# A change to a kernel

A Trainium2 kernel in raw Bass. Each change is traced through the code before it is run; then its result is given, and at the end why.

## The inputs

From the reference program:

~~~python
D_MODEL = 1024
BATCH = 1
SEQ = 128
DEPTH = 2
DEC_BATCH = 1
DEC_SEQ = 256
PAST_LEN = 128
GRID_W = 64
ROPE_BASE = 10000.0
EPS = 1e-6
Q_BLOCK = 128
N_ATTN = (DEPTH + 1) // 2
N_SSD = DEPTH // 2
A_HEADS = 4
A_DQK = 64
A_DV = 2 * A_DQK
A_QK_W = A_HEADS * 2 * A_DQK
A_V_W = A_HEADS * A_DV
B_HEADS = 4
B_NOPE = 128
B_ROPE = 64
B_DQK = B_NOPE + B_ROPE
B_DV = 128
B_Q_LORA = 384
B_KV_LORA = 256
ATTN_SPLITS = (A_QK_W, 2 * A_QK_W, 2 * A_QK_W + A_V_W, 2 * A_QK_W + A_V_W + B_Q_LORA,
               2 * A_QK_W + A_V_W + B_Q_LORA + B_KV_LORA)
ATTN_IN = 2 * A_QK_W + A_V_W + B_Q_LORA + B_KV_LORA + B_ROPE
ATTN_OUT = A_HEADS * A_DV + B_HEADS * B_DV
SSD_DI = 2 * D_MODEL
SSD_P = 64
SSD_H = SSD_DI // SSD_P
SSD_N = 128
SSD_G = 4
SSD_CONV = 3
SSD_CHUNK = 128
SSD_CONV_DIM = SSD_DI + 2 * SSD_G * SSD_N
SSD_IN = SSD_DI + SSD_CONV_DIM + 2 * SSD_H
SSD_SPLITS = (SSD_DI, SSD_DI + SSD_CONV_DIM)
XBC_SPLITS = (SSD_DI, SSD_DI + SSD_G * SSD_N)
N_EXPERTS = 16
TOP_K = 2
~~~

The reference program's inputs, by name, type and shape:

~~~text
x_prompt: float32 [1, 128, 1024]
x_sample: float32 [1, 256, 1024]
cache_a_k: float32 [1, 1, 128, 4, 2, 64]
cache_a_v: float32 [1, 1, 128, 4, 128]
cache_b_ckv: float32 [1, 1, 128, 256]
cache_b_krope: float32 [1, 1, 128, 64]
state_ssd: float32 [1, 1, 2, 32, 64, 128]
c: float32 [1, 1024]
c_ctx: float32 [1024]
mod_w: float32 [2, 1024, 6144]
mod_b: float32 [2, 6144]
norm1_g: float32 [2, 1024]
norm2_g: float32 [2, 1024]
attn_w_in: float32 [1, 1024, 2240]
a_qk_g: float32 [1, 2, 64]
a_lambda: float32 [1, 4, 64]
a_sub_g: float32 [1, 128]
b_qa_g: float32 [1, 384]
b_wq_up: float32 [1, 384, 768]
b_kva_g: float32 [1, 256]
b_wkv_up: float32 [1, 256, 1024]
b_qk_g: float32 [1, 2, 192]
attn_w_out: float32 [1, 1024, 1024]
ssd_w_in: float32 [1, 1024, 5184]
ssd_conv_w: float32 [1, 3, 3072]
ssd_conv_b: float32 [1, 3072]
ssd_dt_bias: float32 [1, 2, 32]
ssd_a_log: float32 [1, 2, 32]
ssd_d: float32 [1, 32]
ssd_norm_g: float32 [1, 2048]
ssd_w_out: float32 [1, 2048, 1024]
router_w: float32 [1024, 16]
router_bias: float32 [16]
moe_w_in: float32 [2, 16, 1024, 512]
moe_w_out: float32 [2, 16, 256, 1024]
shared_w_in: float32 [2, 1024, 512]
shared_w_out: float32 [2, 256, 1024]
~~~

## The kernel

This version passes the check below. Parts that the changes do not touch are left out, as marked.

~~~python
from contextlib import ExitStack
import numpy as np
import concourse.bass as bass
from concourse import mybir
F32 = mybir.dt.float32
F32R = mybir.dt.float32r
ALU = mybir.AluOpType
ACT = mybir.ActivationFunctionType
AX = mybir.AxisListType
P = 128
D = 1024
KC = D // P
NPROMPT = 128
NLAT = 256
NTOK = NPROMPT + NLAT
TILES = NTOK // P
# ... lines 17 to 33 left out
SSD_G = 4
XCH = 16
PIECE = 2048
RAW = 3
SPL = 3
JOB_BANKS = 6
CORE_BANKS = 5
O_BANK = 5
MOD_BANK = 7
# ... lines 43 to 49 stand in the diff
TURN_BANK = 6
MOD_SETS = 6 * D // PIECE
MOD_PIECES = KC
MOD_GROUPS = PIECE // 512
MOD_W = 2 * PIECE // P
D_EXP = 256
PER_GRP = NEXP // NGRP
# ... lines 57 to 61 left out
UNIT = PIECE // 2
UP_PARTS, DOWN_PARTS = KC * 2 * D_EXP // UNIT, 2 * D // UNIT
def expert_order():
    def up(i):
        return [f"u{i}_{part}" for part in range(UP_PARTS)]
    def down(i):
        return [f"d{i}_{part}" for part in range(DOWN_PARTS)]
# ... lines 69 to 71 left out
SLOTS = 2 * RAW
# ... lines 73 to 113 left out
def plan_jobs():
# ... lines 115 to 118 left out
    for u in range(len(UNITS) + 2):
        if u < len(UNITS):
            names += [f"S{u}_0", f"S{u}_1"] if UNITS[u][0] == "A" else [f"S{u}_0"]
        if turned_at(u) is not None:
            names.append(f"turn{turned_at(u)}")
        if u >= 2:
            names.append(f"W{u - 2}")
        if 0 <= u - SUM_AT < HEADS:
            names.append(f"N_o{u - SUM_AT}")
# ... lines 128 to 134 left out
    def moe(layer):
        tok = numbered(f"tok{layer}_", 2 * TILES)
        shu = numbered(f"shu{layer}_", 4)
        add([f"norm{2 * layer + 1}", f"router{layer}"] + tok[:2] + [f"scores{layer}"] + tok[2:] +
            shu[:1] + [f"rank{layer}"] + shu[1:2] + [f"first{layer}"] + shu[2:3] + [f"place{layer}"] + shu[3:] +
            numbered(f"shd{layer}_", KC))
        add(numbered(f"comb{layer}_", KC))
# ... lines 142 to 145 left out
    def turned(hg):
        return ([f"bt{hg // 2}", f"cb{hg // 2}"] if hg % 2 == 0 else []) + [f"xt{hg}_0", f"xt{hg}_1"]
    def states(hg):
        return [f"st{hg}_0", f"st{hg}_1"]
    add(turned(0) + [f"z{XCH - 2}", f"z{XCH - 1}"] + states(0))
    for hg in range(2 * SSD_G):
        more = hg + 1 < 2 * SSD_G
        add([f"y{hg}_0"] + (turned(hg + 1) if more else []) + [f"y{hg}_1", f"y{hg}_2"] +
            (states(hg + 1) if more else []))
    add(numbered("N_y", SSD_G) + numbered("so", KC))
# ... lines 156 to 159 left out
    for n in range(at):
        b = turn % (CORE_BANKS if n in core else JOB_BANKS)
        where.append((b, uses[b]))
# ... lines 163 to 165 left out
JOB, BANK_OF = plan_jobs()
def plan_stream():
    last = {}
    stream = [("mod", (0, 0, m)) for m in range(RAW)]
# ... lines 170 to 173 left out
    for i, (kind, name, job) in enumerate(early):
        stream.append((kind, name))
        if 0 <= i - 2 < LATE_EARLY:
            stream.append(("mod", (0, 1, i - 2)))
        last[name] = JOB[job]
    stream += [("mod", (0, 1, i)) for i in range(LATE_EARLY, MOD_PIECES)]
    for i in range(4):
        stream.append(("split", f"wo{i}"))
# ... lines 182 to 189 left out
    for name, job in ssd:
        stream.append(("split", name))
# ... lines 192 to 194 left out
STREAM, LAST_JOB, LOOP_AT = plan_stream()
SPLITS = [name for kind, name in STREAM if kind == "split"]
SPLIT_NO = {name: i for i, name in enumerate(SPLITS)}
AT = {name: i for i, (kind, name) in enumerate(STREAM)}
CORE_MODS = [piece for pieces in PIECES_AT for piece in pieces]
CORE_SLOTS = (0, 3, 1, 4, 2, 5)
FIRST_MODS = [(0, 0, m) for m in range(RAW, MOD_PIECES)]
FIRST_SLOTS = (0, 3, 1, 4, 2)
# ... lines 203 to 209 stand in the diff
        if i < len(FIRST_SLOTS):
            slot = FIRST_SLOTS[i]
        else:
# ... lines 213 to 224 left out
def build(nc, inp, out):
    ctx = ExitStack()
    with ctx:
        base = 16512
        class Map:
            def __init__(self, at, end=229344):
                self.at, self.end = at, end
            def put(self, name, shape, dt=F32):
                t = nc.alloc_sbuf_tensor_at(name, [P] + shape, dt, offset=self.at)
# ... lines 234 to 237 left out
        raw = m.put("raw", [RAW, PIECE])
        whi = m.put("whi", [SPL, PIECE], F32R)
        wlo = m.put("wlo", [SPL, PIECE], F32R)
        modw = nc.alloc_sbuf_tensor_at("modw", [P, MOD_SLOTS, PIECE], F32, offset=base + RAW * PIECE * 4)
# ... lines 242 to 288 left out
        shared = nc.alloc_sbuf_tensor_at("shared", [P, 3, PIECE], F32, offset=low)
        raw_more = nc.alloc_sbuf_tensor_at("raw_more", [P, RAW, PIECE], F32, offset=low)
# ... lines 291 to 298 left out
        h_blk = nc.alloc_sbuf_tensor_at("h_blk", [P, MAX_BLOCKS * D], F32, offset=h_at)
        y_tok = nc.alloc_sbuf_tensor_at("y_tok", [P, TILES * D], F32, offset=h_at)
# ... lines 301 to 331 left out
        dts_at = mz.at
        dts = mz.put("dts", [8, TILES * 64])
# ... lines 334 to 340 left out
        s1a = mk.put("s1a", [512])
        s1b = nc.alloc_sbuf_tensor_at("s1b", [P, 512], F32, offset=dts_at + TILES * 64 * 4)
        s1 = (s1a, s1b)
# ... lines 344 to 350 stand in the diff
        xtok = mh.put("xtok", [2, TILES, 256])
        btok = mh.put("btok", [TILES, P])
        dskip.append(mh.put("dskip3", [P]))
# ... lines 354 to 357 left out
        def sq_slot(phase, kc):
            return kc if kc < SQS else kc - SQS + phase % 2
        def sq_base(phase):
# ... lines 361 to 367 stand in the diff
        y_dram = [nc.dram_tensor(f"y_rows{layer}", [MAX_BLOCKS * P, D], F32).ap() for layer in range(DEPTH)]
        def sem(name):
            return ctx.enter_context(nc.semaphore(name))
        raw_in = [sem(f"raw_in{i}") for i in range(RAW)]
        mod_in = [sem(f"mod_in{i}") for i in range(MOD_SLOTS)]
        hi_done, lo_done, mod_used = sem("hi_done"), sem("lo_done"), sem("mod_used")
        jobs_done = sem("jobs_done")
        bank_taken = [sem(f"bank_taken{i}") for i in range(JOB_BANKS)]
        tables_in, x_in, katt_in, cache_in, kssd_in = (
            sem("tables_in"), sem("x_in"), sem("katt_in"), sem("cache_in"), sem("kssd_in"))
        silc_ready = sem("silc_ready")
        vec_in, first_low, first_pool = sem("vec_in"), sem("first_low"), sem("first_pool")
        modrow_ready, mod_turned, mod_ready = sem("modrow_ready"), sem("mod_turned"), sem("mod_ready")
        cos_done = sem("cos_done")
        xr_ready, shared_in = sem("xr_ready"), [sem(f"shared_in{i}") for i in range(3)]
        sq_ready, sq_used, h_ready, hhi_ready, hlo_ready = (
            sem("sq_ready"), sem("sq_used"), sem("h_ready"), sem("hhi_ready"), sem("hlo_ready"))
        dve_step = sem("dve_step")
        lam_in, first_by_dve, lam_exp = sem("lam_in"), sem("first_by_dve"), sem("lam_exp")
        asq_ready, rms_ready, roped = sem("asq_ready"), sem("rms_ready"), sem("roped")
        nmax_ready, w_ready = sem("nmax_ready"), sem("w_ready")
        o_done, o_taken, osq_ready, o_normed, ohi_ready, olo_ready = (
            sem("o_done"), sem("o_taken"), sem("osq_ready"), sem("o_normed"), sem("ohi_ready"), sem("olo_ready"))
        groups_ready, place_ready, kmoe_in, gain_ready = (
            sem("groups_ready"), sem("place_ready"), sem("kmoe_in"), sem("gain_ready"))
        class LoopSems:
            def __init__(self, layer):
                def own(name):
                    return sem(f"{name}_{layer}")
                self.e_in = [own(f"e_in{i}") for i in range(RAW_SLOTS)]
                self.e_lo = own("e_lo")
                self.e_used = own("e_used")
                self.e_hi = own("e_hi")
                self.next_in = own("next_in")
                self.perm_done, self.blk_hi_ready, self.blk_lo_ready = (
                    own("perm_done"), own("blk_hi_ready"), own("blk_lo_ready"))
                self.gate_ready, self.silu_ready, self.hid_ready = (
                    own("gate_ready"), own("silu_ready"), own("hid_ready"))
                self.turned, self.ht_hi_ready, self.ht_lo_ready = (
                    own("turned"), own("ht_hi_ready"), own("ht_lo_ready"))
                self.y_ready, self.y_out = own("y_ready"), own("y_out")
        loop_sems = [LoopSems(layer) for layer in range(DEPTH)]
        rows_out, tok_out, lists_ready, h0_in, h_in, pool_step = (
            sem("rows_out"), sem("tok_out"), sem("lists_ready"), sem("h0_in"), sem("h_in"), sem("pool_step"))
        y_in = sem("y_in")
# ... lines 413 to 417 left out
        dt_by_dve, dt_by_act, dt_ready, acs_out, rowb_in = (
            sem("dt_by_dve"), sem("dt_by_act"), sem("dt_ready"), sem("acs_out"),
            [sem(f"rowb_in{i}") for i in range(ROWS)])
        pads_ready, conv_ready, conv_out = sem("pads_ready"), sem("conv_ready"), sem("conv_out")
# ... lines 422 to 433 stand in the diff
        def k(name, i=0, n=None):
            a, b = KONST[name]
            return kon[:, a + i:(a + i + n if n else b)]
# ... lines 437 to 445 left out
        def finished(eng, job):
            eng.wait_ge(jobs_done, job + 1)
        def taken(eng, job):
            b, before = BANK_OF[job]
            eng.wait_ge(bank_taken[b], before + 1)
# ... lines 451 to 453 left out
        def raw_unit(j):
            slot = j % RAW_SLOTS
            return unit(raw if slot < SLOTS else raw_more, slot)
        def bk(job):
            return bank[BANK_OF[job][0]]
        def took(ins, job):
            ins.then_inc(bank_taken[BANK_OF[job][0]], 1)
        def piece(t, name):
            return t[:, SPLIT_NO[name] % SPL, :]
        block = ctx.enter_context(nc.Block())
        @block.sync
        def _(sp):
            def load(pos):
                if pos >= RAW:
                    kind, name = STREAM[pos - RAW]
                    if kind == "mod":
                        sp.wait_ge(mod_used, MOD_NO[name] + 1)
                    elif kind == "split":
                        sp.wait_ge(lo_done, SPLIT_NO[name] + 1)
                    else:
                        finished(sp, LAST_JOB[name])
                sp.dma_start(raw[:, pos % RAW, :], inp["stream"][pos]).then_inc(raw_in[pos % RAW], 16)
            def moe(layer):
# ... lines 477 to 480 left out
                for t in range(TILES):
                    for i in (2 * t, 2 * t + 1):
                        taken(sp, JOB[f"tok{layer}_{i}"])
                    sp.dma_start(h_dram[layer][t * P:(t + 1) * P, :], h_tok[:, t, :]).then_inc(tok_out, 16)
                sp.wait_ge(groups_ready, layer + 1)
                sp.wait_ge(lo_done, SPLIT_NO["sow7" if layer else "wo3"] + 1)
                sp.sem_inc(ls.e_lo, RAW_SLOTS)
                count = block_count(sp)
                with sp.Fori(0, count) as it:
                    grp = sp.value_load(blk_grp[0:1, bass.ds(it, 1)], min_val=0, max_val=NGRP - 1)
                    for j in range(GRP_UNITS):
                        if j == GRP_UNITS // 2:
# ... lines 493 to 496 left out
                            sp.dma_start(h_next[:, :].unsqueeze(1), h_blk3[:, bass.ds(following, 1), :]).then_inc(ls.next_in, 16)
                        if j == SLOTS + 2:
                            finished(sp, JOB[f"shu{layer}_1"])
# ... lines 500 to 507 left out
            for pos in range(RAW):
                load(pos)
# ... lines 510 to 512 left out
            for pos in range(RAW, AT["wo0"]):
                load(pos)
            for i, name in enumerate(CORE_MODS):
# ... lines 516 to 522 left out
                if i == len(CORE_MODS) - WO_KEPT:
                    for pos in range(AT["wo0"], AT["wo0"] + RAW):
                        load(pos)
                sp.dma_start(modw[:, slot, :], inp["wide_mods"][len(FIRST_MODS) + i]).then_inc(mod_in[slot], 16)
            for pos in range(AT["wo0"] + RAW, LOOP_AT[0]):
                load(pos)
            moe(0)
            for pos in range(LOOP_AT[0], AT["sow3"]):
                load(pos)
            def fetch_rows(n):
                hg, t = n // TILES, n % TILES
                for dr in range(2):
                    r = dr * 32 + 4 * hg
                    sp.dma_start(rowb[:, n % ROWS, dr, :].rearrange("p (h l) -> p h l", h=4),
                                 acs_dram[r:r + 4, t * P:(t + 1) * P].partition_broadcast(P)).then_inc(
                        rowb_in[n % ROWS], 16)
            def fetch_state(hg):
                if hg >= 2:
                    finished(sp, JOB[f"y{hg - 2}_2"])
# ... lines 542 to 549 left out
            for n in range(TILES * 2 * SSD_G):
                hg, t = divmod(n, TILES)
                if n >= 2:
                    finished(sp, JOB[f"y{(n - 2) // TILES}_{(n - 2) % TILES}"])
                if n + 2 < TILES * 2 * SSD_G:
                    fetch_rows(n + 2)
                if t == 1:
                    taken(sp, JOB[f"st{hg}_0"])
                    for dr in range(2):
                        sp.dma_start(out["new_s"][:, dr, hg * 256:(hg + 1) * 256],
                                     pf[:, dr * 256:(dr + 1) * 256]).then_inc(pf_out, 16)
                    if hg + 1 < 2 * SSD_G:
# ... lines 562 to 567 stand in the diff
            for kc in range(KC):
                taken(sp, JOB[f"comb1_{kc}"])
                sp.dma_start(out["yT"][:, kc, :], x[:, kc, :]).then_inc(stores, 16)
            sp.wait_ge(stores, 16 * (KC + 4))
        @block.gpsimd
        def _(pool):
            def low_step(q, i):
                w = slice(i * PIECE // LOW_STEPS, (i + 1) * PIECE // LOW_STEPS)
                pos = AT[SPLITS[q]]
                if i == 0:
                    pool.wait_ge(hi_done, q + 1)
                ins = pool.tensor_tensor(wlo[:, q % SPL, w], raw[:, pos % RAW, w], whi[:, q % SPL, w].bitcast(F32),
                                         ALU.subtract)
                if i == LOW_STEPS - 1:
                    ins.then_inc(lo_done, 1)
# ... lines 583 to 604 left out
            pos0 = AT["bqc01"]
            pool.wait_ge(raw_in[pos0 % RAW], 16 * (pos0 // RAW + 1))
            pool.wait_ge(mod_used, 5)
            pool.tensor_copy(whi[:, 0, UNIT:], raw[:, pos0 % RAW, UNIT:]).then_inc(first_pool, 1)
# ... lines 609 to 611 left out
            for i in range(2):
                part = slice(UNIT + 512 * i, UNIT + 512 * (i + 1))
                ins = pool.tensor_tensor(wlo[:, 0, part], raw[:, pos0 % RAW, part], whi[:, 0, part].bitcast(F32),
                                         ALU.subtract)
            ins.then_inc(lo_done, 1)
            pool.wait_ge(hlo_ready, KC)
            def low_to(name):
                while nlow[0] <= SPLIT_NO[name]:
# ... lines 620 to 627 left out
            cos2 = ka("cos").unsqueeze(1).to_broadcast([P, 2, NLAT])
# ... lines 629 to 642 left out
            pool.wait_ge(lo_done, SPLIT_NO["wo1"])
            nlow[0] = SPLIT_NO["wo1"]
            low_to("wo3")
            moe(0)
            low_to("sow0")
            taken(pool, JOB[f"comb0_{KC - 1}"])
            fill_results(1)
            wdt3 = dts[:, 4, :].rearrange("p (t d) -> p t d", t=TILES)
            def weighted_x(hg, half):
                if half == 0:
                    taken(pool, JOB[f"xt{hg}_1"])
                    if hg:
                        finished(pool, JOB[f"st{hg - 1}_1"])
                for i, (t, dr) in enumerate(((0, 0), (0, 1), (1, 0), (2, 1))):
                    h = dr * 32 + 4 * hg
                    if i // 2 == half:
                        pool.tensor_tensor(
# ... lines 660 to 670 stand in the diff
                    for dr in range(2):
                        i = (hg * 2 + t - 1) * 2 + dr
                        pool.wait_ge(row_exp, i + 1)
                        e4 = rowb[:, n % ROWS, dr, :].rearrange("p (h l) -> p h l", h=4)
                        pool.tensor_tensor(
                            e4, e4, bc[:, 4 + hg // 2, t * P:(t + 1) * P].unsqueeze(1).to_broadcast([P, 4, P]),
                            ALU.mult).then_inc(ce_ready, 1)
# ... lines 678 to 683 stand in the diff
                    low_step(SPLIT_NO["sow2"], hg - LOW_STEPS)
            nlow[0] = SPLIT_NO["sow3"]
            for c in range(XCH):
                pool.wait_ge(yhi_ready, c + 1)
                pool.tensor_tensor(ylo[:, c, :], xf[:, c, :], yhi[:, c, :].bitcast(F32),
                                   ALU.subtract).then_inc(ylo_ready, 1)
            pool.wait_ge(lo_done, SPLIT_NO["sow4"])
            nlow[0] = SPLIT_NO["sow4"]
# ... lines 692 to 694 left out
        def _(act):
            def split(q):
                pos = AT[SPLITS[q]]
                act.wait_ge(raw_in[pos % RAW], 16 * (pos // RAW + 1))
# ... lines 699 to 702 left out
                act.copy(whi[:, q % SPL, :], raw[:, pos % RAW, :]).then_inc(hi_done, 1)
            nsplit = [1]
            def split_to(name):
                while nsplit[0] <= SPLIT_NO[name]:
                    split(nsplit[0])
                    nsplit[0] += 1
            def mod_rows(s):
# ... lines 710 to 714 left out
                act.copy(modrow[:, :], bank[MOD_BANK][:, :]).then_inc(modrow_ready, 1)
# ... lines 716 to 719 left out
            def inverse_root(dst, n, w, feats):
                finished(act, n)
                act.activation(dst, bk(n)[:, 0:w], ACT.Ln, bias=k("eps"), scale=1.0 / feats).then_inc(log_done, 1)
                logs[0] += 1
                act.wait_ge(log_done, logs[0])
                took(act.activation(dst, dst, ACT.Exp, scale=-0.5), n)
# ... lines 726 to 734 left out
            def norm_affine(phase, kc):
# ... lines 736 to 738 left out
                for cls, (a, e) in enumerate(CLASSES):
                    ins = act.activation(hn[:, kc, a:e], hn[:, kc, a:e], ACT.Identity,
                                         bias=modcol(layer, 3 * which, kc, cls),
                                         scale=gain[:, phase, 2 * kc + cls:2 * kc + cls + 1])
# ... lines 743 to 764 left out
            for kc in range(KC):
                if kc >= SQS:
                    act.wait_ge(sq_used, kc - SQS + 1)
                if kc == SQS:
                    act.wait_ge(first_by_dve, 3)
                    act.activation(lam[:, 2:4], lam[:, 0:2], ACT.Exp).then_inc(lam_exp, 1)
# ... lines 771 to 775 left out
            act.wait_ge(raw_in[pos0 % RAW], 16 * (pos0 // RAW + 1))
            act.copy(whi[:, 0, 0:UNIT], raw[:, pos0 % RAW, 0:UNIT]).then_inc(hi_done, 1)
# ... lines 778 to 845 left out
            for u in range(len(UNITS) + 2):
                if u < len(UNITS):
# ... lines 848 to 852 left out
                    for i in range(2 if kind == "A" else 1):
                        job = JOB[f"S{u}_{i}"]
                        took(act.activation(e_sb[:, u % 2, i, 0:nk], bk(job)[:, 0:nk], ACT.Exp,
                                            bias=stat[:, u % 2, i:i + 1], scale=1.0,
# ... lines 857 to 859 left out
                if u >= 2:
# ... lines 861 to 866 left out
                    if (u - 2) % TILES == 1 and e >= 1:
# ... lines 868 to 870 left out
                        act.copy(o_sb[:, e - 1, :], bank[O_BANK + (e - 1) % 2][:, 0:NTOK]).then_inc(o_taken, 1)
# ... lines 872 to 882 left out
                if 0 <= u - WO_HI_AT < LOW_STEPS:
                    q, i = SPLIT_NO["wo0"], u - WO_HI_AT
                    if i == 0:
                        act.wait_ge(raw_in[AT["wo0"] % RAW], 16 * (AT["wo0"] // RAW + 1))
# ... lines 887 to 898 left out
            act.copy(hhi[:, h, :], bank[O_BANK + h % 2][:, 0:NTOK]).then_inc(ohi_ready, 1)
            nsplit[0] = SPLIT_NO["wo1"]
            def moe(layer, x_jobs):
# ... lines 902 to 923 left out
                def blk_part(it, base=PERM_BANK):
                    act.wait_ge(ls.perm_done, it * 2 + 2)
                    act.copy(blk_hi[:, 0:4, :], bank[base][:, :].rearrange("p (k f) -> p k f", k=4))
                    act.copy(blk_hi[:, 4:8, :], bank[base + 1][:, :].rearrange("p (k f) -> p k f", k=4)).then_inc(
# ... lines 928 to 932 left out
                def silu(it, i):
                    j = EXPERT_ORDER.index(f"u{i}_{UP_PARTS - 1}")
                    act.wait_ge(ls.e_used, it * GRP_UNITS + (j + 1 + SLOTS))
                    act.activation(sg_e[:, i % 2, :], bank[U_BANK + i % 2][:, 0:D_EXP], ACT.Silu).then_inc(
# ... lines 937 to 941 left out
                def result_out(it):
                    act.wait_ge(ls.e_used, it * GRP_UNITS + (GRP_UNITS + SLOTS))
                    act.wait_ge(ls.y_out, it * 16 + 16)
                    for half in range(2):
                        act.copy(y_sb[:, half * 512:(half + 1) * 512], bank[Y_BANK + half][:, :]).then_inc(ls.y_ready, 1)
                    act.wait_ge(ls.y_ready, it * 2 + 2)
# ... lines 948 to 1001 left out
            act.activation(dts[:, 7, 0:64], v("a_log"), ACT.Exp).then_inc(dt_by_act, 1)
# ... lines 1003 to 1009 left out
            def conv_silu(i, dst, c):
                act.wait_ge(conv_ready, i + 1)
                bias = v("conv_b", c, 1)
                act.activation(dst[:, 0:NPROMPT], ct[:, i % 2, 0:NPROMPT], ACT.Silu, bias=bias)
                act.activation(dst[:, NPROMPT:NTOK], ct[:, i % 2, NPROMPT + 1:NTOK + 1], ACT.Silu,
                               bias=bias).then_inc(conv_out, 1)
# ... lines 1016 to 1023 left out
            act.wait_ge(dt_by_dve, 1)
            act.activation(dts[:, 2, :], dts[:, 1, :], ACT.Exp, scale=-1.0).then_inc(dt_by_act, 1)
            act.wait_ge(dt_by_dve, 2)
            act.activation(dts[:, 5, :], dts[:, 3, :], ACT.Ln).then_inc(dt_by_act, 1)
# ... lines 1028 to 1034 left out
            act.activation(dts[:, 6, :], bk(n)[:, 192:384], ACT.Exp)
            took(act.copy(dts[:, 5, :], bk(n)[:, 0:192]), n)
            n = JOB["cs1"]
            finished(act, n)
            took(act.activation(dts[:, 3, :], bk(n)[:, 0:192], ACT.Exp), n)
            conv_step(4)
            conv_step(5)
            split_to("xsw0")
            n = JOB["csT"]
            finished(act, n)
# ... lines 1045 to 1052 stand in the diff
                split_to(f"xsw{i + 1}" if i < 7 else "zw0")
                conv_step(8 + 2 * i)
                conv_step(9 + 2 * i)
            conv_step(24)
# ... lines 1057 to 1060 left out
            for i in range(7):
                split_to(f"zw{i + 1}" if i < 6 else "sow0")
                gate_out(2 * i)
                gate_out(2 * i + 1)
            split_to("sow1")
            def turned_out(hg):
                if hg % 2 == 0:
                    n = JOB[f"bt{hg // 2}"]
# ... lines 1069 to 1075 stand in the diff
            def skip_weights(hg):
                if hg >= 2:
                    finished(act, JOB[f"y{hg - 2}_2"])
                for c in range(2):
                    act.activation(dskip[hg % 2 * 2 + c][:, :], k("ident"), ACT.Copy,
                                   scale=v("ssd_d", 2 * hg + c, 1)).then_inc(dskip_ready, 1)
            def third_high(i):
                q = SPLIT_NO["sow2"]
                if i == 0:
                    act.wait_ge(raw_in[AT["sow2"] % RAW], 16 * (AT["sow2"] // RAW + 1))
                w = slice(i * PIECE // LOW_STEPS, (i + 1) * PIECE // LOW_STEPS)
# ... lines 1087 to 1113 stand in the diff
                    if t == 0:
                        if hg:
                            act.wait_ge(pf_out, 32 * hg)
                        out_of(f"st{hg}_0", (pf[:, :], bk(JOB[f"st{hg}_0"])[:, 0:512]))
                    if t == 1 and hg + 1 < 2 * SSD_G:
# ... lines 1119 to 1122 left out
            nsplit[0] = SPLIT_NO["sow3"]
            act.wait_ge(y_ready, 2 * SSD_G * TILES)
# ... lines 1125 to 1130 left out
            for g in range(SSD_G):
# ... lines 1132 to 1134 left out
                if g + 1 < SSD_G:
# ... lines 1136 to 1141 left out
            act.wait_ge(pf_out, 32 * 2 * SSD_G)
            moe(1, JOB["so0"])
        @block.vector
        def _(dve):
            steps = [0]
            def step(ins):
                ins.then_inc(dve_step, 1)
                steps[0] += 1
            def settle():
                dve.wait_ge(dve_step, steps[0])
            def add_mod(layer, s):
                in_core = (layer, s) in CORE_SETS
                job = JOB[f"turn{CORE_SETS.index((layer, s))}"] if in_core else None
                from_bank = bk(job) if in_core else bank[TURN_BANK]
# ... lines 1156 to 1186 left out
            def norm(phase):
                if phase == 0:
                    dve.wait_ge(hi_done, 1)
                    dve.tensor_tensor(wlo[:, 0, 0:UNIT], raw[:, AT["bqc01"] % RAW, 0:UNIT],
                                      whi[:, 0, 0:UNIT].bitcast(F32), ALU.subtract).then_inc(first_low, 1)
                for kc in range(KC + AHEAD):
                    if kc < KC and phase:
                        scaled_x(kc)
                    if kc >= AHEAD:
                        d = kc - AHEAD
                        if d % 2:
                            dve.wait_ge(h_ready, KC * phase + d + 1)
                            step(dve.tensor_copy(hhi[:, d, :], hn[:, d, :]))
# ... lines 1200 to 1202 left out
                        dve.tensor_tensor(hlo[:, d, :], hn[:, d, :], hhi[:, d, :].bitcast(F32),
                                          ALU.subtract).then_inc(hlo_ready, 1)
# ... lines 1205 to 1324 left out
            def out_lo(h):
                dve.wait_ge(ohi_ready, h + 1)
                dve.tensor_tensor(hlo[:, h, :], o_sb[:, h, :], hhi[:, h, :].bitcast(F32), ALU.subtract).then_inc(
                    olo_ready, 1)
            dve.wait_ge(roped, 6)
            for u in range(len(UNITS) + 1):
# ... lines 1331 to 1341 left out
                if u >= 1:
# ... lines 1343 to 1353 left out
                    if kind == "A":
# ... lines 1355 to 1359 left out
                        dve.scalar_tensor_tensor(w_sb[:, w % 2, 0:nk], e_sb[:, w % 2, 0, 0:nk], st[:, 4:5],
                                                 e_sb[:, w % 2, 1, 0:nk], ALU.mult, ALU.subtract).then_inc(w_ready, 1)
# ... lines 1362 to 1380 left out
                if u >= WO_LO_AT:
                    q = SPLIT_NO["wo0"]
                    dve.wait_ge(hi_done, q + 1)
                    dve.wait_ge(lo_done, q)
                    for i in range(2 * (u - WO_LO_AT), 2 * (u - WO_LO_AT) + 2):
# ... lines 1386 to 1388 left out
                        if i == LOW_STEPS - 1:
                            ins.then_inc(lo_done, 1)
# ... lines 1391 to 1394 left out
            dve.tensor_tensor(hlo[:, h, :], bank[O_BANK + h % 2][:, 0:NTOK], hhi[:, h, :].bitcast(F32),
                              ALU.subtract).then_inc(olo_ready, 1)
# ... lines 1397 to 1508 left out
            def moe(layer):
# ... lines 1510 to 1532 left out
                def low_e(it, j):
                    dve.wait_ge(ls.e_hi, it * GRP_UNITS + (j + 1))
                    dve.tensor_tensor(unit(wlo, j), raw_unit(j), unit(whi, j).bitcast(F32),
                                      ALU.subtract).then_inc(ls.e_lo, 1)
# ... lines 1537 to 1541 left out
                def turned_lo(it, i):
                    dve.wait_ge(ls.ht_hi_ready, it * PER_GRP + (i + 1))
                    dve.tensor_tensor(ht_lo[:, i % 2, :, :], bank[T_BANK + i % 2][:, 0:2 * P].rearrange(
                        "p (c t) -> p c t", c=2), ht_hi[:, i % 2, :, :].bitcast(F32), ALU.subtract).then_inc(
                        ls.ht_lo_ready, 1)
                def one_block(it, last):
                    dve.tensor_copy(gate_now[:, :].unsqueeze(1), slot_row[:, bass.ds(it, 1), 0:PER_GRP]).then_inc(ls.gate_ready, 1)
# ... lines 1549 to 1588 left out
                for kc in range(KC):
                    residual(JOB[f"shd{layer}_{kc}"], layer, 5, kc)
                for kc in range(KC):
                    residual(JOB[f"comb{layer}_{kc}"], layer, 5, kc)
# ... lines 1593 to 1608 left out
            took(dve.tensor_tensor(dts[:, 0, :].rearrange("p (t d) -> p t d", t=TILES),
                                   bk(n)[:, 0:192].rearrange("p (t d) -> p t d", t=TILES),
                                   v("dt_bias").unsqueeze(1).to_broadcast([P, TILES, 64]), ALU.add), n)
            taken(dve, n)
            dve.scalar_tensor_tensor(dts[:, 1, :], dts[:, 0, :], -1.0, dts[:, 0, :], ALU.mult, ALU.max).then_inc(
                dt_by_dve, 1)
            dve.wait_ge(dt_by_act, 2)
            dve.tensor_scalar(dts[:, 3, :], dts[:, 2, :], 1.0, None, ALU.add).then_inc(dt_by_dve, 1)
            dve.wait_ge(dt_by_dve, 2)
            step(dve.tensor_scalar(dts[:, 4, :], dts[:, 3, :], -1.0, None, ALU.add))
            settle()
            step(dve.tensor_scalar(dts[:, 1, :], dts[:, 4, :], 0.0, None, ALU.is_equal))
            settle()
            step(dve.tensor_tensor(dts[:, 4, :], dts[:, 4, :], dts[:, 1, :], ALU.add))
            settle()
            step(dve.reciprocal(dts[:, 4, :], dts[:, 4, :]))
            dve.wait_ge(dt_by_act, 3)
            step(dve.tensor_tensor(dts[:, 5, :], dts[:, 5, :], dts[:, 1, :], ALU.add))
            settle()
            step(dve.tensor_tensor(dts[:, 5, :], dts[:, 5, :], dts[:, 4, :], ALU.mult))
            settle()
            step(dve.tensor_tensor(dts[:, 5, :], dts[:, 5, :], dts[:, 2, :], ALU.mult))
            settle()
            step(dve.scalar_tensor_tensor(dts[:, 0, :], dts[:, 0, :], 0.0, dts[:, 5, :], ALU.max, ALU.add))
            settle()
            step(dve.tensor_scalar(dts[:, 7, 0:64], dts[:, 7, 0:64], -1.0, None, ALU.mult))
            settle()
            dve.tensor_tensor(dts[:, 1, :].rearrange("p (t d) -> p t d", t=TILES),
                              dts[:, 0, :].rearrange("p (t d) -> p t d", t=TILES),
                              dts[:, 7, 0:64].unsqueeze(1).to_broadcast([P, TILES, 64]), ALU.mult).then_inc(dt_ready, 1)
            def conv(i):
                job, c = (JOB[f"bc{i}"], XCH + i) if i < 8 else (JOB[f"xs{i - 8}"], i - 8)
                taken(dve, job)
                if i >= 2:
                    dve.wait_ge(conv_out, i - 1)
                w = NTOK + 1
                t = ct[:, i % 2, 0:w]
                step(dve.tensor_scalar(t, cv[:, i % 2, 0:w], v("conv_w", c, 1), None, ALU.mult))
                settle()
                step(dve.scalar_tensor_tensor(t, cv[:, i % 2, 1:1 + w], v("conv_w", 24 + c, 1), t, ALU.mult, ALU.add))
                settle()
                dve.scalar_tensor_tensor(t, cv[:, i % 2, 2:2 + w], v("conv_w", 48 + c, 1), t, ALU.mult,
                                         ALU.add).then_inc(conv_ready, 1)
            for i in range(4):
# ... lines 1653 to 1664 stand in the diff
                ts = slice(t * P, (t + 1) * P)
                finished(dve, n)
                both = slice(2 * hg, 2 * hg + 2)
                ins = dve.tensor_tensor(xf[:, both, ts], bk(n)[:, 0:2 * P].rearrange("p (c l) -> p c l", c=2),
                                        z[:, both, ts], ALU.mult)
                took(ins, n)
# ... lines 1671 to 1678 stand in the diff
            dve.wait_ge(kssd_in, 32)
            def masked_cb(g):
                n = JOB[f"cb{g}"]
                finished(dve, n)
                if g:
                    dve.wait_ge(seg_masked, 12 * g)
                c3 = bk(n)[:, 0:NTOK].rearrange("p (t l) -> p t l", t=TILES)
                dve.tensor_tensor(cbm[0], c3, ks("upto").unsqueeze(1).to_broadcast([P, TILES, P]), ALU.mult)
                took(dve.tensor_tensor(cbm[1], c3, ks("since").unsqueeze(1).to_broadcast([P, TILES, P]),
                                       ALU.mult), n)
                taken(dve, n)
            def next_state(hg):
                dve.wait_ge(s0_in[hg % 2], 16 * (hg // 2 + 1))
                for dr in range(2):
                    dve.tensor_tensor(
                        s1[hg % 2][:, dr * 256:(dr + 1) * 256].rearrange("p (h d) -> p h d", h=4),
                        s0[:, hg % 2, dr * 256:(dr + 1) * 256].rearrange("p (h d) -> p h d", h=4),
                        dec_at[dr][:, 4 * hg:4 * hg + 4].unsqueeze(2).to_broadcast([P, 4, 64]), ALU.mult).then_inc(s0_decayed, 1)
                n = JOB[f"st{hg}_1"]
# ... lines 1698 to 1714 stand in the diff
            dve.wait_ge(lo_done, q)
# ... lines 1716 to 1723 stand in the diff
                    dve.wait_ge(seg_exp, 2 * n + dr + 1)
                    s4 = seg[:, n % SEGS, dr, :].rearrange("p (h l) -> p h l", h=4)
                    dve.tensor_tensor(s4, s4, cbm[dr][:, t, :].unsqueeze(1).to_broadcast([P, 4, P]),
                                      ALU.mult).then_inc(seg_masked, 1)
                if n % 6 == 5 and hg + 1 < 2 * SSD_G:
                    masked_cb(n // 6 + 1)
# ... lines 1730 to 1736 stand in the diff
            def add_group_squares(g):
                for i in range(1, 4):
                    dve.wait_ge(ysq_ready, 4 * g + i + 1)
# ... lines 1740 to 1743 left out
            for g in range(SSD_G):
# ... lines 1745 to 1749 left out
                if g + 1 < SSD_G:
                    add_group_squares(g + 1)
            q = SPLIT_NO["sow3"]
            dve.wait_ge(hi_done, q + 1)
            dve.wait_ge(lo_done, q)
            dve.tensor_tensor(wlo[:, q % SPL, :], raw[:, AT["sow3"] % RAW, :], whi[:, q % SPL, :].bitcast(F32),
                              ALU.subtract).then_inc(lo_done, 1)
# ... lines 1757 to 1760 left out
        def _(pe):
# ... lines 1762 to 1770 left out
            def split_in(name):
                pe.wait_ge(lo_done, SPLIT_NO[name] + 1)
            def mod_piece(name):
                layer, s, m_ = name
                if name in AT:
                    pos = AT[name]
                    pe.wait_ge(raw_in[pos % RAW], 16 * (pos // RAW + 1))
                    w = raw[:, pos % RAW, :]
# ... lines 1779 to 1787 left out
                for grp in range(MOD_GROUPS):
                    ins = pe.matmul(bank[MOD_BANK][32 * grp:32 * grp + 32, :], silc[:, m_, :],
# ... lines 1790 to 1792 left out
            def turn_mod(layer, s):
                in_core = (layer, s) in CORE_SETS
                dst = opened(JOB[f"turn{CORE_SETS.index((layer, s))}"]) if in_core else bank[TURN_BANK]
# ... lines 1796 to 1866 left out
            for i, name in enumerate(("wq012", "wq345")):
                pos = AT[name]
                pe.wait_ge(raw_in[pos % RAW], 16 * (pos // RAW + 1))
# ... lines 1870 to 1880 left out
            pe.wait_ge(raw_in[pos % RAW], 16 * (pos // RAW + 1))
# ... lines 1882 to 2161 left out
            dta = dts[:, 1, :].rearrange("p (t d) -> p t d", t=TILES)
# ... lines 2163 to 2178 left out
            for t in range(TILES):
                ins = pe.transpose(dst[0:64, t * P:(t + 1) * P], dts[:, 5, t * 64:(t + 1) * 64], k("ident"))
# ... lines 2181 to 2186 left out
            def turned(hg):
# ... lines 2188 to 2198 left out
                for j, tiles in enumerate(((0, 1), (2,))):
                    dst = opened(JOB[f"xt{hg}_{j}"])
# ... lines 2201 to 2205 left out
            def states(hg):
                taken(pe, JOB[f"bt{hg // 2}"])
                pe.wait_ge(xw_ready, 4 * hg + 4)
                for j in range(2):
                    dst = opened(JOB[f"st{hg}_{j}"])
# ... lines 2211 to 2215 left out
            def outputs(hg, t):
                n = TILES * hg + t
                dst = opened(JOB[f"y{hg}_{t}"])
                taken(pe, JOB[f"xt{hg}_1"])
                pe.wait_ge(dskip_ready, 2 * hg + 2)
                def skip(c):
                    for p_ in range(2):
                        cols = slice(64 * p_, 64 * p_ + 64)
# ... lines 2224 to 2229 stand in the diff
                    pe.wait_ge(s0_in[hg % 2], 16 * (hg // 2 + 1))
                    taken(pe, JOB[f"st{hg}_1"])
                for c in range(2):
                    if c:
                        skip(1)
                    terms = []
# ... lines 2236 to 2242 stand in the diff
                            first_chunk = (t == 1) if dr == 0 else (t == 2)
                            st = s0[:, hg % 2, :] if first_chunk else s1[hg % 2][:, :]
                            for p_ in range(2):
                                i = 2 * c + p_
                                o = dr * 256 + i * 64
                                terms.append((p_, st[:, o:o + 64], rowb[:, n % ROWS, dr, i * P:(i + 1) * P]))
                    for j, (p_, lhs, rhs) in enumerate(terms):
                        ins = pe.matmul(dst[64 * p_:64 * p_ + 64, c * P:(c + 1) * P], lhs, rhs,
                                        start=False, stop=j >= len(terms) - 2, skip_group_check=True)
# ... lines 2252 to 2256 left out
            for hg in range(2 * SSD_G):
                outputs(hg, 0)
                if hg + 1 < 2 * SSD_G:
# ... lines 2260 to 2262 left out
                if hg + 1 < 2 * SSD_G:
# ... lines 2264 to 2278 left out
            def out_chunks(jobs, g):
                steps = [(kc, i) for kc in range(4 * g, 4 * g + 4) for i in jobs]
                if g == SSD_G - 1:
# ... lines 2282 to 2294 left out
            for g in range(SSD_G):
                out_chunks(range(SPL), g)
                if g + 2 < SSD_G:
                    group_sum(g + 2)
            for i in range(SPL, KC):
                split_in(f"sow{i}")
                opened(JOB[f"so{i}"])
                for g in range(SSD_G):
# ... lines 2303 to 2357 left out
def lay_experts(a):
    out = np.empty((DEPTH, NGRP, GRP_UNITS, P, UNIT), np.float32)
    for layer in range(DEPTH):
        for g in range(NGRP):
            for j, name in enumerate(EXPERT_ORDER):
                e, part = g * PER_GRP + int(name[1]), int(name[3])
# ... lines 2364 to 2452 left out
~~~

## The check

Each version is built for the chip and then run in the instruction-level simulator with its race detector on. The run must end, and the outputs must be finite and agree with the reference within bounds. A version can fail by a data race, a semaphore race, a deadlock, NaN or inf, wrong values, a read of memory that it has not written, or a refusal by the build. The simulator fills memory that was never written with NaN and refuses most reads of bytes that still belong to an earlier tile.

## Change 1, to the kernel above

~~~diff
--- before.py
+++ after.py
@@ -43,7 +43,6 @@
 MOD_SLOTS = 2 * SPL
 ROWS, SEGS = 4, 3
 LOW_STEPS = 4
-TINY = 1e-36
 CBM_BANK = 6
 AHEAD = 3
 LN_EXP = 6
@@ -203,7 +202,7 @@
 WIDE_MODS = FIRST_MODS + CORE_MODS
 MODS = [(0, 0, m) for m in range(RAW)] + FIRST_MODS + [(0, 1, m) for m in range(MOD_PIECES)] + CORE_MODS
 MOD_NO = {name: i for i, name in enumerate(MODS)}
-SOW_AT = {9: "sow3", 16: "sow4", 23: "sow5"}
+SOW_AT = {23: "sow5"}
 def wide_places():
     where, before, last, uses, turn = {}, {}, [None] * MOD_SLOTS, [0] * MOD_SLOTS, 0
     for i, name in enumerate(WIDE_MODS):
@@ -344,7 +343,9 @@
         pf = mk.put("pf", [512])
         rowb = mk.put("rowb", [ROWS, 2, 512])
         dskip = [mk.put("dskip0", [P]), mk.put("dskip1", [P]),
-                 nc.alloc_sbuf_tensor_at("dskip2", [P, P], F32, offset=dts_at)]
+                 nc.alloc_sbuf_tensor_at("dskip2", [P, P], F32, offset=dts_at + 7 * TILES * 64 * 4)]
+        xdt = [raw[:, AT[name] % RAW, 0:2 * TILES * 256].rearrange("p (d t c) -> p d t c", d=2, t=TILES)
+               for name in ("sow0", "sow1")]
         mh = Map(low, free)
         seg = mh.put("seg", [SEGS, 2, 512])
         xw = mh.put("xw", [4, 256])
@@ -361,7 +362,6 @@
             return sum(KC - 1 - p % 2 for p in range(phase))
         bank = [ctx.enter_context(nc.psum_tensor(f"bank{i}", [P, 512], F32)) for i in range(8)]
         cbm = [bank[CBM_BANK + dr][:, 0:NTOK].rearrange("p (t l) -> p t l", t=TILES) for dr in range(2)]
-        acs_at = [bank[CBM_BANK][:, NTOK:NTOK + 64], bank[CBM_BANK][:, NTOK + 64:], bank[CBM_BANK + 1][:, NTOK:NTOK + 64]]
         dec_at = [bank[CBM_BANK + 1][:, NTOK + 64 + 32 * dr:NTOK + 96 + 32 * dr] for dr in range(2)]
         acs_dram = nc.dram_tensor("acs_rows", [64, NTOK], F32).ap()
         h_dram = [nc.dram_tensor(f"h_rows{layer}", [NTOK, D], F32).ap() for layer in range(DEPTH)]
@@ -422,12 +422,13 @@
         wdt_ready, xw_ready, s0_in, s0_decayed, pf_out = (
             sem("wdt_ready"), sem("xw_ready"), [sem("s0_in0"), sem("s0_in1")], sem("s0_decayed"),
             sem("pf_out"))
-        seg_clamped, seg_exp, seg_masked, row_exp, ce_ready, dskip_ready, y_ready = (
-            sem("seg_clamped"), sem("seg_exp"), sem("seg_masked"), sem("row_exp"), sem("ce_ready"),
+        seg_formed, seg_exp, seg_masked, row_exp, ce_ready, dskip_ready, y_ready = (
+            sem("seg_formed"), sem("seg_exp"), sem("seg_masked"), sem("row_exp"), sem("ce_ready"),
             sem("dskip_ready"), sem("y_ready"))
         ysq_ready, ysq_added, yn_ready, yhi_ready, ylo_ready = (
             sem("ysq_ready"), sem("ysq_added"), sem("yn_ready"), sem("yhi_ready"), sem("ylo_ready"))
         stores, log_done = sem("stores"), sem("log_done")
+        xdt_ready = sem("xdt_ready")
         def v(name, i=0, n=None):
             a, b = VEC[name]
             return vec[:, a + i:(a + i + n if n else b)]
@@ -562,6 +563,9 @@
                         fetch_state(hg + 1)
                 if n in SOW_AT:
                     load(AT[SOW_AT[n]])
+            finished(sp, JOB[f"y{2 * SSD_G - 1}_{TILES - 1}"])
+            load(AT["sow3"])
+            load(AT["sow4"])
             for pos in range(AT["sow6"], LOOP_AT[1]):
                 load(pos)
             moe(1)
@@ -660,11 +664,24 @@
                             xw[:, i, :].rearrange("p (h d) -> p h d", h=4),
                             xtok[:, hg % 2, t, :].rearrange("p (h d) -> p h d", h=4),
                             wdt3[:, t, h:h + 4].unsqueeze(2).to_broadcast([P, 4, 64]), ALU.mult).then_inc(xw_ready, 1)
+            dt4 = dts[:, 0, :].rearrange("p (t r h) -> p t r h", t=TILES, r=2)
+            def stepped_x(hg, t):
+                pool.wait_ge(lo_done, SPLIT_NO["sow1" if hg % 2 else "sow0"] + 1)
+                taken(pool, JOB[f"xt{hg}_1"])
+                if hg >= 2:
+                    finished(pool, JOB[f"y{hg - 2}_{TILES - 1}"])
+                pool.tensor_tensor(
+                    xdt[hg % 2][:, :, t, :].rearrange("p r (h d) -> p r h d", h=4),
+                    xtok[:, hg % 2, t, :].rearrange("p (h d) -> p h d", h=4).unsqueeze(1).to_broadcast([P, 2, 4, 64]),
+                    dt4[:, t, :, 4 * hg:4 * hg + 4].unsqueeze(3).to_broadcast([P, 2, 4, 64]),
+                    ALU.mult).then_inc(xdt_ready, 1)
             pool.wait_ge(wdt_ready, 1)
             pool.wait_ge(conv_out, 24)
             finished(pool, JOB["z15"])
             weighted_x(0, 0)
             weighted_x(0, 1)
+            for t in range(TILES):
+                stepped_x(0, t)
             for hg in range(2 * SSD_G):
                 for t in range(1, TILES):
                     n = TILES * hg + t
@@ -678,6 +695,8 @@
                 if hg + 1 < 2 * SSD_G:
                     weighted_x(hg + 1, 0)
                     weighted_x(hg + 1, 1)
+                    for t in range(TILES):
+                        stepped_x(hg + 1, t)
                 if hg == LOW_STEPS:
                     pool.wait_ge(lo_done, SPLIT_NO["sow2"])
                 if hg >= LOW_STEPS:
@@ -1045,8 +1064,6 @@
             took(act.copy(acsT[0:64, :], bk(n)[0:64, 0:NTOK]), n)
             taken(act, n)
             act.dma_start(acs_dram, acsT[0:64, :]).then_inc(acs_out, 16)
-            act.wait_ge(dt_by_dve, 3)
-            act.activation(dts[:, 7, :], dts[:, 7, :], ACT.Ln).then_inc(dt_by_act, 1)
             conv_step(6)
             conv_step(7)
             for i in range(8):
@@ -1069,7 +1086,7 @@
                     out_of(f"bt{hg // 2}", (btok[:, :, :], bk(n)[:, 0:NTOK].rearrange("p (t n) -> p t n", t=TILES)))
                 if hg >= 2:
                     act.wait_ge(xw_ready, 4 * (hg - 1))
-                    finished(act, JOB[f"y{hg - 2}_2"])
+                    act.wait_ge(xdt_ready, TILES * (hg - 1))
                 out_of(f"xt{hg}_0", (xtok[:, hg % 2, 0:2, :],
                                      bk(JOB[f"xt{hg}_0"])[:, 0:512].rearrange("p (t c) -> p t c", t=2)))
                 out_of(f"xt{hg}_1", (xtok[:, hg % 2, 2, :], bk(JOB[f"xt{hg}_1"])[:, 0:256]))
@@ -1087,27 +1104,21 @@
                 ins = act.copy(whi[:, q % SPL, w], raw[:, AT["sow2"] % RAW, w])
                 if i == LOW_STEPS - 1:
                     ins.then_inc(hi_done, 1)
-            bias3 = dts[:, 7, :].rearrange("p (t d) -> p t d", t=TILES)
             skip_weights(0)
             gate_out(XCH - 2)
             finished(act, JOB["z15"])
             turned_out(0)
             gate_out(XCH - 1)
             exp_and_log()
-            act.wait_ge(dt_by_dve, 4)
             for hg in range(2 * SSD_G):
                 for t in range(TILES):
                     n = TILES * hg + t
                     for dr in range(2):
-                        act.wait_ge(seg_clamped, 2 * n + dr + 1)
-                        for i in range(4):
-                            h = dr * 32 + 4 * hg + i
-                            part = seg[:, n % SEGS, dr, i * P:(i + 1) * P]
-                            ins = act.activation(part, part, ACT.Exp,
-                                                 bias=bias3[:, t, h:h + 1], scale=1.0)
-                        ins.then_inc(seg_exp, 1)
+                        act.wait_ge(seg_formed, 2 * n + dr + 1)
+                        act.activation(seg[:, n % SEGS, dr, :], seg[:, n % SEGS, dr, :],
+                                       ACT.Exp).then_inc(seg_exp, 1)
                     if t < TILES - 1:
-                        act.wait_ge(seg_clamped, 2 * (n + 1) + 2)
+                        act.wait_ge(seg_formed, 2 * (n + 1) + 2)
                         for dr in range(2):
                             act.activation(rowb[:, (n + 1) % ROWS, dr, :], rowb[:, (n + 1) % ROWS, dr, :],
                                            ACT.Exp).then_inc(row_exp, 1)
@@ -1653,12 +1664,7 @@
                 conv(i)
             taken(dve, JOB["cs1"])
             dve.tensor_tensor(dts[:, 4, :], dts[:, 3, :], dts[:, 0, :], ALU.mult).then_inc(wdt_ready, 1)
-            dve.tensor_scalar(dts[:, 7, :], dts[:, 0, :], TINY, None, ALU.max).then_inc(dt_by_dve, 1)
-            for i in range(4, 12):
-                conv(i)
-            dve.wait_ge(dt_by_act, 4)
-            dve.tensor_tensor(dts[:, 7, :], dts[:, 7, :], dts[:, 5, :], ALU.subtract).then_inc(dt_by_dve, 1)
-            for i in range(12, 24):
+            for i in range(4, 24):
                 conv(i)
             def gated(hg, t):
                 n = JOB[f"y{hg}_{t}"]
@@ -1671,8 +1677,6 @@
                 taken(dve, n)
                 dve.sem_inc(y_ready, 1)
             dec3 = dts[:, 6, :].rearrange("p (t d) -> p t d", t=TILES)
-            for t in range(TILES):
-                step(dve.tensor_copy(acs_at[t], dts[:, 5, t * 64:(t + 1) * 64]))
             for dr in range(2):
                 step(dve.tensor_copy(dec_at[dr], dec3[:, 1 + dr, 32 * dr:32 * dr + 32]))
             settle()
@@ -1698,17 +1702,18 @@
                 finished(dve, n)
                 dve.wait_ge(s0_decayed, 2 * (hg + 1))
                 took(dve.tensor_tensor(s1[hg % 2][:, :], s1[hg % 2][:, :], bk(n)[:, 0:512], ALU.add), n)
-            def clamped(n):
+            def differences(n):
                 hg, t = divmod(n, TILES)
                 dve.wait_ge(rowb_in[n % ROWS], 32 * (n // ROWS + 1))
                 if n >= SEGS:
                     finished(dve, JOB[f"y{(n - SEGS) // TILES}_{(n - SEGS) % TILES}"])
                 for dr in range(2):
-                    h = dr * 32 + 4 * hg
-                    dve.tensor_tensor(seg[:, n % SEGS, dr, :].rearrange("p (h l) -> p h l", h=4),
-                                      rowb[:, n % ROWS, dr, :].rearrange("p (h l) -> p h l", h=4),
-                                      acs_at[t][:, h:h + 4].unsqueeze(2).to_broadcast([P, 4, P]),
-                                      ALU.min).then_inc(seg_clamped, 1)
+                    for i in range(4):
+                        own = dts[:, 5, 64 * t + 32 * dr + 4 * hg + i:64 * t + 32 * dr + 4 * hg + i + 1]
+                        ins = dve.tensor_scalar(seg[:, n % SEGS, dr, i * P:(i + 1) * P],
+                                                rowb[:, n % ROWS, dr, i * P:(i + 1) * P], own, own,
+                                                ALU.min, ALU.subtract)
+                    ins.then_inc(seg_formed, 1)
             masked_cb(0)
             q = SPLIT_NO["sow1"]
             dve.wait_ge(hi_done, q + 1)
@@ -1716,8 +1721,8 @@
             dve.tensor_tensor(wlo[:, q % SPL, :], raw[:, AT["sow1"] % RAW, :], whi[:, q % SPL, :].bitcast(F32),
                               ALU.subtract).then_inc(lo_done, 1)
             finished(dve, JOB["z15"])
-            clamped(0)
-            clamped(1)
+            differences(0)
+            differences(1)
             for n in range(TILES * 2 * SSD_G):
                 hg, t = divmod(n, TILES)
                 for dr in range(2):
@@ -1730,7 +1735,7 @@
                 if n:
                     gated((n - 1) // TILES, (n - 1) % TILES)
                 if n + 2 < TILES * 2 * SSD_G:
-                    clamped(n + 2)
+                    differences(n + 2)
                 if t == 0:
                     next_state(hg)
             gated(2 * SSD_G - 1, TILES - 1)
@@ -2224,6 +2229,7 @@
                         pe.matmul(dst[cols, c * P:(c + 1) * P], dskip[hg % 2 * 2 + c][:, cols],
                                   xf[:, 2 * hg + c, t * P:(t + 1) * P], start=True, stop=False, skip_group_check=True)
                 skip(0)
+                pe.wait_ge(xdt_ready, n + 1)
                 pe.wait_ge(seg_masked, 2 * n + 2)
                 if t:
                     pe.wait_ge(ce_ready, 4 * hg + 2 * t)
@@ -2236,7 +2242,7 @@
                     for dr in range(2):
                         for p_ in range(2):
                             i = 2 * c + p_
-                            terms.append((p_, xtok[:, hg % 2, t, i * 64:(i + 1) * 64],
+                            terms.append((p_, xdt[hg % 2][:, dr, t, i * 64:(i + 1) * 64],
                                           seg[:, n % SEGS, dr, i * P:(i + 1) * P]))
                     if t:
                         for dr in range(2):
~~~

### Trace

1. Hunks in order.
   - `TINY` goes. `SOW_AT` keeps only `23: "sow5"`.
   - `dskip2` moves from row 0 of `dts` to row 7.
   - `xdt[0]` and `xdt[1]` are laid over the `raw` slots of `sow0` and `sow1`.
   - `acs_at` (PSUM banks 6 and 7) goes. `seg_clamped` becomes `seg_formed`. `xdt_ready` is added.
   - SP loads `sow3` and `sow4` after the last `y` job.
   - Pool gains `stepped_x`, called for hg=0 and then for hg+1 in the loop.
   - ACT loses the Ln of row 7 and the `dt_by_dve` waits for 3 and 4. `turned_out` waits on `xdt_ready` instead of job `y{hg-2}_2`. The four biased Exp become one per direction.
   - DVE loses the TINY max, the subtract and the `acs_at` copies. `clamped` becomes `differences`, with four `tensor_scalar` per direction.
   - PE waits `xdt_ready >= n + 1` and reads `xdt` as the stationary operand.

2. Arithmetic. The old weight was exp(min(r, own) + ln(max(dt, TINY)) - own), applied to x. The new one is exp(min(r, own) - own), applied to dt·x. `differences` takes `own` from row 5, column 64t + 32dr + 4hg + i, the column `acs_at[t]` was copied from. `ALU.min` then `ALU.subtract` gives min(r, own) - own, which is at most 0, so Exp stays at or below 1. In `dt4`, "(t r h)" with r=2 splits 192 columns into 3·2·32, so `dt4[:, t, r, 4hg+i]` is column 64t + 32r + 4hg + i. The token is the partition in `xtok`, in `seg` and in `dts`. The values agree; for dt below 1e-36 the difference is negligible.

3. Shapes. `xdt` takes 2·3·256 = 1536 of the 2048 floats in a slot. The output `[:, :, t, :]` is [P,2,256], viewed as [P,2,4,64]. `xtok` becomes [P,1,4,64] and is broadcast to [P,2,4,64]. dt is [P,2,4,1], broadcast to the same shape. Does this exceed the instruction? The Trainium skill's page "DVE: scalar operands, raw-bit mode, write accounting and state across instructions" gives the tensor-tensor layout as three 3-D patterns, and its "SBUF — State Buffer" page carries the partition count apart from the step/count pairs. The dt operand has free steps 32, 1, 0, which is three dims and fits. All operands are SBUF, so Pool may touch them. In `tensor_scalar` both pointer scalars are fp32 [P,1], so they share a dtype.

4. Is row 0 of `dts` intact when Pool reads it? DVE's last write there is the max/add with `settle()`. It precedes the `wdt_ready` increment, and Pool waits `wdt_ready >= 1`. `dskip2` used to write row 0 and no longer does. `s1b` starts at row 1 and spans 512 floats: rows 1 and 2, and 128 columns of row 3. Row 0 survives to hg=7.

5. Row 5. ACT's copy from the `cs` bank precedes its `cs1` activation on the in-order queue, and DVE passes `taken(dve, JOB["cs1"])` before any `differences`. `s1b` ends in row 3. Any overlay in the map lines left out is not visible; no printed line writes row 5 later.

6. Row 7. `dskip2` needs 512 bytes of 768. The row held exp(a_log), negated by DVE and read for the product that increments `dt_ready`. ACT reaches `skip_weights(1)` only after waiting for the `cs` jobs, which consume that product. The Ln and bias contents, which would have conflicted, are removed. Closed.

7. Counters. `dt_by_act` now ends at 3: a_log Exp 1, Exp 2, Ln 3. DVE waits 2 and 3, and the wait for 4 is gone. `dt_by_dve` ends at 2 and the waits for 3 and 4 are gone. In `differences` only the last of four instructions increments, so each direction adds one: n=0 gives 2, n=11 gives 24, n=23 gives 48. ACT waits 2n+dr+1 for `seg` and 2(n+1)+2 for the row Exp; DVE queue order puts the first three instructions before the counted one. ACT increments `seg_exp` once per direction, matching DVE's 2n+dr+1.

8. First writes to `xdt`. `stepped_x(0, 0)` waits `lo_done` past `sow0`, so both readers of that raw slot have finished. `stepped_x(1, t)` waits past `sow1`. That increment comes from DVE before its loop, after `masked_cb(0)` and `hi_done`, neither of which depends on Pool's loop. The two slots differ if the `sow` pieces are adjacent, as the load ranges imply, and `sow2` keeps the third slot for `low_step`.

9. Reuse of `xdt`. hg=2 writes slot 0 after `y0_2`; hg=7 writes slot 1 after `y5_2`. PE at n waits n+1 and Pool increments in order 3hg+t, so n=11 needs 12, which is `stepped_x(3, 2)`. Closed.

10. Reuse of `xtok`. Could ACT overwrite it while it is read? The old PE reads are gone. The remaining readers are `weighted_x(hg-2)`, covered by `xw_ready >= 4(hg-1)`, and `stepped_x(hg-2)`, covered by `xdt_ready >= 3(hg-1)`. For hg=2 that is 3, exactly hg=0's three increments. For hg=7 it is 18, reached by hg=5. `skip_weights` retains its own `finished(y{hg-2}_2)`.

11. Does Pool's new wait close a cycle? In iteration hg, `stepped_x(hg+1)` waits for `y{hg-1}_2`. That job needs `ce_ready` and `xdt_ready` of hg-1, both issued by Pool in earlier iterations. PE's `states(hg+1)` needs `xw_ready`, issued just before. `turned_out(hg+1)` needs `stepped_x(hg-1)`, issued at Pool iteration hg-2. For hg=0, `stepped_x(1)` needs no `y` job. At hg=7 no `stepped_x` is made and `low_step` finishes `sow2`. No cycle.

12. Loads. At n=23 SP loads `sow5` after `lo_done` passes `sow2`, which Pool gives in hg=7 without further help from SP: the row fetches it depends on are issued earlier. Then `finished(y7_2)` covers PE's last reads of both `xdt` slots, and only then do `sow3` and `sow4` overwrite them. Pool's writes come before through `xdt_ready` and PE. The `raw_in` semaphores are per slot, so loading `sow5` first does not mix counts. `sow6` waits for `lo_done` of `sow3`, whose load is already issued.

13. Removed PSUM copies. `dec_at` is still written and settled; `cbm` is unchanged. No printed reader of `acs_at`, `bias3` or `TINY` remains.

14. Weighing. The riskiest new access is Pool's write of `xdt` into live staging slots. It is closed at the start by the `lo_done` wait, between turns by `finished(pool, y{hg-2}_2)`, and at the end by SP's `finished` on the last `y` job. What remains is the three-free-dim broadcast operand at the build and unseen overlays of `dts`. No printed line leads to a failure, so the forecast is a pass.

Verdict before the run: it passes the check (chance of passing: 85 in 100).

### Result

The version passed the check. It also gave the right result on a Trainium2 chip.

## Why change 1 passed

A near version produced NaN or inf:

~~~text
NonfiniteError: dt.float32@seg_135_set+512:[[3072, 128], [1, 512]]_acted has 1878 nonfinite elements, 2.8656005859375%
~~~

From that version to this one (the hunks that bear on the fault; 3 others are left out):

~~~diff
--- before.py
+++ after.py
@@ -1712,9 +1709,10 @@
                     finished(dve, JOB[f"y{(n - SEGS) // TILES}_{(n - SEGS) % TILES}"])
                 for dr in range(2):
-                    h = dr * 32 + 4 * hg
-                    dve.tensor_tensor(seg[:, n % SEGS, dr, :].rearrange("p (h l) -> p h l", h=4),
-                                      rowb[:, n % ROWS, dr, :].rearrange("p (h l) -> p h l", h=4),
-                                      acs_at[t][:, h:h + 4].unsqueeze(2).to_broadcast([P, 4, P]),
-                                      ALU.subtract).then_inc(seg_formed, 1)
+                    for i in range(4):
+                        own = dts[:, 5, 64 * t + 32 * dr + 4 * hg + i:64 * t + 32 * dr + 4 * hg + i + 1]
+                        ins = dve.tensor_scalar(seg[:, n % SEGS, dr, i * P:(i + 1) * P],
+                                                rowb[:, n % ROWS, dr, i * P:(i + 1) * P], own, own,
+                                                ALU.min, ALU.subtract)
+                    ins.then_inc(seg_formed, 1)
             masked_cb(0)
             q = SPLIT_NO["sow1"]
@@ -1731,6 +1729,6 @@
                     dve.wait_ge(seg_exp, 2 * n + dr + 1)
                     s4 = seg[:, n % SEGS, dr, :].rearrange("p (h l) -> p h l", h=4)
-                    dve.scalar_tensor_tensor(s4, s4, 1.0, cbm[dr][:, t, :].unsqueeze(1).to_broadcast([P, 4, P]),
-                                             ALU.min, ALU.mult).then_inc(seg_masked, 1)
+                    dve.tensor_tensor(s4, s4, cbm[dr][:, t, :].unsqueeze(1).to_broadcast([P, 4, P]),
+                                      ALU.mult).then_inc(seg_masked, 1)
                 if n % 6 == 5 and hg + 1 < 2 * SSD_G:
                     masked_cb(n // 6 + 1)
~~~

The easiest break is the exponent of the decay. `seg` is multiplied by the masked `cbm` only after Exp, so Exp also runs on pairs that the mask later zeroes. For these, `rowb` can exceed `own`. The line that holds is the `tensor_scalar` in `differences` with `own, own, ALU.min, ALU.subtract`: min(r, own) - own is at most 0, so Exp stays at or below 1. The earlier kernel had the same protection in `ALU.min`, with the subtraction in the bias.

The near version formed r - own with only `ALU.subtract` and took `ALU.min` with 1.0 after Exp. Its message names the ACT output of `seg` at offset 512 with row pitch 3072: SEGS·2·512 = 3072, so this is slot 0, dr = 1. Of 128·512 = 65536 elements, 1878 are non-finite, which is 2.87%. Overflow to inf is the likely form. The late minimum would make an inf 1, but the check refuses the value on the way; that rule comes from the check's text and the message. The near version on a chip: not run.

The new `stepped_x` writes are also ordered: `lo_done` frees the raw slots, `finished(pool, JOB[f"y{hg - 2}_{TILES - 1}"])` guards reuse, and PE waits `xdt_ready` for n + 1.

The trace in hindsight. The forecast was right. Step 2 decided it: min(r, own) - own "is at most 0, so Exp stays at or below 1", which is exactly what the near version lacked. Step 14 ranked the `xdt` write as riskiest instead; steps 8, 9 and 12 close that too. The counts recompute: `seg_formed` 2, 24 and 48; `xdt_ready` 12 at n = 11 and 18 before `turned_out(7)`. Step 3 leaned on a Vector-engine layout for a Pool operand, and the run settles that the build takes it. Step 5 rested on unseen overlays of `dts` and step 8 on the `sow` pieces being adjacent in the stream; the pass reports no fault from either.

To carry over. When a decay's exponent is reformed and its mask is applied after Exp, check that the difference is bounded above before the Exp instruction, masked pairs included; a minimum after Exp leaves non-finite values on the way.
